# A change to a kernel

A Trainium2 kernel in raw Bass. Each change is traced through the code before it is run; then its result is given, and at the end why.

## The inputs

From the reference program:

~~~python
D_MODEL = 1024
BATCH = 1
SEQ = 256
DEPTH = 1
RET_HEADS = 8
RET_HEAD_DIM = 64
RET_WIDTH = RET_HEADS * RET_HEAD_DIM
RET_CHUNK = 128
MLA_HEADS = 8
MLA_NOPE_DIM = 64
MLA_ROPE_DIM = 32
MLA_V_DIM = 64
MLA_Q_RANK = 256
MLA_KV_RANK = 128
MLA_WIDTH = MLA_HEADS * MLA_V_DIM
MIX_WIDTH = RET_WIDTH + MLA_WIDTH
IN_WIDTH = 4 * RET_WIDTH + MLA_Q_RANK + MLA_KV_RANK + MLA_ROPE_DIM
D_FF = 2816
CONV_WIDTH = 3
Q_BLOCK = 128
ROPE_BASE = 10000.0
EPS = 1e-6
ATTN_GROUPS = ((128, 1), (512, 4), (2048, 16))
ATTN_HEADS_PER_GROUP = 8
ATTN_HEAD_DIM = 64
ATTN_BLOCK = 128
N_ATTN_HEADS = len(ATTN_GROUPS) * ATTN_HEADS_PER_GROUP
ATTN_QKV_WIDTH = 3 * N_ATTN_HEADS * ATTN_HEAD_DIM
ATTN_OUT = ATTN_HEADS_PER_GROUP * ATTN_HEAD_DIM
GLA_HEADS = 4
GLA_DK = D_MODEL // 2
GLA_DV = D_MODEL
GLA_HK = GLA_DK // GLA_HEADS
GLA_HV = GLA_DV // GLA_HEADS
GLA_GATE_RANK = 16
GLA_TAU = 16.0
GLA_CHUNK = 64
D_FF_2 = 4 * D_MODEL
N_BRANCHES = 2
D_IN = sum(_IN_SIZES)
def setup_inputs(seed=0):
    out = dict(first_inputs(seed))
    for name, value in second_inputs(seed + 1).items():
        if name != "x":
            out[name + "_2"] = value
    return out
def setup_inputs(seed=0):
    import zlib
    import numpy as np
    out = dict(_drawn_inputs(seed))
    spreads = {}
    factors = {'ret_gn_w': 5.306,
     'mla_q_norm_w': 8.0,
     'mla_kv_norm_w': 8.0,
     'ffn_norm_w': 3.346,
     'conv_b': 6.606,
     'norm1_g_2': 3.893,
     'attn_q_norm_g_2': 8.0,
     'attn_k_norm_g_2': 8.0,
     'gla_gate_bias_2': 4.11,
     'gla_out_norm_g_2': 8.0,
     'branch_gate_bias_2': 4.026,
     'norm2_g_2': 3.252}
    for name, (base, spread) in spreads.items():
        noise = np.random.default_rng([zlib.crc32(name.encode()), seed]).standard_normal(out[name].shape)
        drawn = base * np.exp(spread * noise) if base else spread * noise
        out[name] = __import__('jax').numpy.asarray(drawn.astype(out[name].dtype))
    for name, factor in factors.items():
        out[name] = (out[name] * factor).astype(out[name].dtype)
    return out
~~~

## The kernel

This version passes the check below. Parts that the changes do not touch are left out, as marked.

~~~python
from collections import namedtuple
from contextlib import ExitStack
import numpy as np
import concourse.bass as bass
from concourse import mybir
P = 128
F32 = mybir.dt.float32
F32R = mybir.dt.float32r
I32 = mybir.dt.int32
ALU = mybir.AluOpType
ACT = mybir.ActivationFunctionType
AX = mybir.AxisListType
TOKENS, D = 256, 1024
TT = TOKENS // P
KT = D // P
EPS = 1e-6
RAW, RING = 3, 4
HALF = 1024
RH, RD = 8, 64
RW = RH * RD
MH, NOPE, PE_D, MV = 8, 64, 32, 64
QK = NOPE + PE_D
# ... lines 23 to 25 left out
AH, AG, AD = 8, 3, 64
DIL = (1, 4, 16)
GH, GK, GV = 4, 128, 256
# ... lines 29 to 39 left out
VEC = {}
# ... lines 41 to 57 left out
def constants():
# ... lines 59 to 72 left out
    for a in range(TT):
        keys = (a + 1) * P
        d = a * P + i[:, None] - np.arange(keys)[None, :]
        for g, dil in enumerate(DIL):
            ok = (d >= 0) & (d % dil == 0) & (d <= P * dil)
            at = C_DIL + 3 * P * a + g * keys
            t[:, at:at + keys] = np.where(ok, 0.0, NEG)
# ... lines 80 to 83 left out
    t[:, C_LEVEL + LEVELS * P:C_END] = np.eye(P)
    return t
M_FF1 = 16
M_IN2 = M_FF1 + 3 * CH1
# ... lines 88 to 90 left out
M_BR = M_GATE + 8
M_OUT2 = M_BR + 6
M_FF2 = M_OUT2 + 4
# ... lines 94 to 100 stand in the diff
MAGIC = 1.5 * 2 ** 23
ROOT_GUESS = 0x5F3759DF
def slab_table(w):
# ... lines 104 to 107 left out
    w_in, w_in_2 = w.w_in[0], w.w_in_2[0]
    one = chunk(w_in, 2048, 2464) + chunk(w_in, 0, 512) + chunk(w_in, 512, 1024)
    one += [(rows(w.w_uq[0], 0, 2, 0, 768), 768, 0), (rows(w.w_ukv[0], 0, 1, 0, 1024), 512, 0)]
    one += chunk(w_in, 1024, 1536) + chunk(w_in, 1536, 2048)
    mixer = chunk(w.w_out[0], 0, 512) + chunk(w.w_out[0], 512, 1024)
    one += [mixer[n] for n in (0, 2, 1, 3)]
    assert len(one) == M_FF1
    two = chunk(w_in_2, GQ0, GQ0 + 512) + chunk(w_in_2, GK0, GK0 + 512)
    two += [(rows(w_in_2, 0, KT, GA0, GA0 + 16), 64, 0)]
    two += chunk(w_in_2, GV0, GV0 + 512) + chunk(w_in_2, GV0 + 512, GV0 + 1024)
    for g in range(AG):
        for part in range(3):
            two += chunk(w_in_2, part * AW + g * 512, part * AW + g * 512 + 512)
    for c in (GR0, GR0 + 512):
        two += chunk(w_in_2, c, c + 512)
    for c in range(GG0, GG0 + 2048, 256):
        two += [(rows(w_in_2, 0, KT, c, c + 256), HALF, 256)]
    for c in (0, 512):
        two += [(rows(w.w_attn_branch_2[0], 0, 4, c, c + 512), HALF, 512)]
        two += [(rows(w.w_gla_branch_2[0], 0, KT, q, q + 256), HALF, 256) for q in (c, c + 256)]
# ... lines 128 to 130 left out
    return {**dict(enumerate(one)), **{M_IN2 + n: t for n, t in enumerate(two)}}
def ffn_columns(m):
    if m < M_IN2:
# ... lines 134 to 140 stand in the diff
    "trig_arg trig latent_scaled latents_turned latents_hi latents_lo "
    "mla_q_ready mla_k_ready mla_q_turned mla_k_turned mla_qT mla_kT mla_scores mla_masked mla_max mla_exp "
    "mla_turned mla_pt mla_pv mla_o "
    "ret_roped ret_q_turned ret_k_turned ret_qT ret_kT ret_scores ret_masked ret_o_head ret_copied "
# ... lines 145 to 155 left out
def two_blocks_kernel(nc, w, consts, out):
    with ExitStack() as ctx:
# ... lines 158 to 160 left out
        raw = sb("raw", [P, RAW, 2 * HALF])
        w_hi = sb("w_hi", [P, RING, HALF], F32R)
        w_lo = sb("w_lo", [P, RING, HALF], F32R)
        h_hi = sb("h_hi", [P, KT, TOKENS], F32R)
        h_lo = sb("h_lo", [P, KT, TOKENS], F32R)
# ... lines 166 to 171 left out
        heads_newton = sb("heads_newton", [P, 2, 16])
        st = sb("stats", [P, 96])
        arena = sb("arena", [P, 26016])
# ... lines 175 to 180 stand in the diff
        def area(at, *dims):
            n = 1
            for d in dims:
                n *= d
            v = arena[:, at:at + n]
            if len(dims) == 2:
                return v.rearrange("p (a b) -> p a b", b=dims[1])
            if len(dims) == 3:
                return v.rearrange("p (a b c) -> p a b c", b=dims[1], c=dims[2])
            if len(dims) == 4:
                return v.rearrange("p (a b c d) -> p a b c d", b=dims[1], c=dims[2], d=dims[3])
            return v
        def column(name, k=0):
            r = VEC[name][0] + k
            return vec[:, r:r + 1]
        def flat(v):
            return v.rearrange("p a b -> p (a b)")
        def raw_half(r, half, size, cols):
            if not cols:
                return raw[:, r, half * size:(half + 1) * size]
            c = cols // 2
            return raw[:, r, 0:2 * size].rearrange("p (k c) -> p k c", c=cols)[:, :, half * c:(half + 1) * c]
        def pair(c, width=512):
            return bank[:, 2 * (c % 2):2 * (c % 2) + 2, 0:width]
        xn = area(0, TT, D)
        proj = area(4096, TT, 2464)
        causal = area(9024, 3 * P)
        decay = area(9408, RH, 3 * P)
        q_tok = area(12480, TT, MH, QK)
        k_tok = area(14016, TT, MH, QK)
        kv = area(15552, TT, MH, NOPE + MV)
        mqT = area(17600, MH, TOKENS)
        mkT = area(19648, MH, TOKENS)
        rqT = area(21696, RH // 2, TOKENS)
        rkT = area(22720, RH // 2, TOKENS)
# ... lines 216 to 221 stand in the diff
        pos_i = area(25664, TT)
        pos_f = area(25666, TT)
        invf = area(25668, 48)
# ... lines 225 to 264 left out
        def _(sp):
            def load_slab(slot, m, dst, src):
                if not isinstance(m, int) or m >= RAW:
                    sp.wait_ge(s.lo_done, m * 2 - 2 * RAW + 2)
                sp.dma_start(dst, src).then_inc(raw_in[slot], 16)
            def load(m):
                src = table[m][0]
                _, k, c = src.shape
                load_slab(m % RAW, m, raw[:, m % RAW, 0:k * c].rearrange("p (k c) -> p k c", c=c), src)
            def load_ffn(m0, i, src):
# ... lines 275 to 290 stand in the diff
            load_ffn(M_FF1, None, up[:, :, 0:256])
            load_ffn(M_FF1 + 1, None, up[:, :, FF1:FF1 + 256])
            with sp.Fori(0, CH1 // 2) as i:
                for e in range(2):
                    m = M_FF1 + 2 + 3 * e
# ... lines 296 to 299 left out
            load(M_IN2)
            sp.wait_ge(s.mm_done, 2 * M_FF1)
            sp.dma_start(fw, w.final_norm_w.rearrange("(o d) -> o d", o=1).to_broadcast([P, D])).then_inc(s.fw_in, 16)
            sp.dma_start(gate_up[0:16, :], w.gla_gate_up_2[0]).then_inc(s.gate_up_in, 16)
            sp.dma_start(levels, consts[:, C_LEVEL:C_END].rearrange("p (l c) -> p l c", c=P)).then_inc(s.levels_in, 16)
            for m in range(M_IN2 + 1, M_IN2 + 5):
                load(m)
            sp.wait_ge(s.x_added, 1)
            sp.dma_start(dil, consts[:, C_DIL:C_LEVEL]).then_inc(s.dil_in, 16)
# ... lines 309 to 319 left out
            for a in range(TT):
                sp.wait_ge(s.x_added, 2 + a)
                sp.dma_start(out[0].rearrange("(a p) d -> a p d", p=P)[a], x[:, a, :]).then_inc(s.out_stored, 16)
            sp.wait_ge(s.out_stored, 16 * TT)
        @block.gpsimd
        def _(gp):
            steps = 0
            def link(ins):
                nonlocal steps
                steps += 1
                ins.then_inc(s.pool_chain, 1)
                gp.wait_ge(s.pool_chain, steps)
# ... lines 332 to 343 left out
        def _(pe):
# ... lines 345 to 348 left out
            LAST = "last"
# ... lines 350 to 376 left out
            def chunk_rows(n, c, width, lhs, ready=None, halves=(0, 1, 2, 3), kn=2, free=None):
                if halves == LAST:
                    last_halves(n + 2, width, (4, 6), kn, lhs, [[(pair(c, width)[:, a], 0, width)] for a in range(TT)],
                                ready)
                    return
                for e in halves:
                    if e == 0:
                        pe.wait_ge(acc_free[c % 2], c // 2 if free is None else free)
                    half_rows(n + e, width, kn * e, kn, lhs, [[(pair(c, width)[:, a], 0, width)] for a in range(TT)],
                              e == 0, e == KT // kn - 1, ready)
# ... lines 387 to 398 left out
            def turn_x(src, added, banks=(4, 5, 6, 7)):
                for a in range(TT):
                    added(a)
                    for k in range(KT):
                        ins = turn(bank[:, banks[k // 2], k % 2 * TOKENS + a * P:k % 2 * TOKENS + (a + 1) * P],
                                   src[:, a, k * P:(k + 1) * P])
                        if a == 1 and k % 2 == 1:
                            ins.then_inc(s.x_turned, 1)
# ... lines 407 to 414 left out
                    if k % 2 == 1 or k == count - 1:
                        ins.then_inc(done, 1)
# ... lines 417 to 430 stand in the diff
                half_rows(12 + k, 768, k, 1, al, [[(bank[:, UQ_BANKS[a], :], 0, 512),
                                                   (bank[:, UQ_BANKS[a] + 1, 0:256], 512, 768)] for a in range(TT)],
# ... lines 433 to 436 left out
            chunk_rows(16, 7, 512, h, halves=(0, 1), free=2)
            pe.wait_ge(s.acc_free1, 3)
# ... lines 439 to 446 stand in the diff
            for hd in range(MH):
                for a in range(TT):
                    at = hd % 2 * TOKENS + a * P
                    ins = turn(bank[0:QK, 4 + hd // 2, at:at + P], q_tok[:, a, hd, :])
                if hd % 2:
                    ins.then_inc(s.mla_q_turned, 1)
            chunk_rows(20, 8, 512, h, halves=(0,))
            pe.wait_ge(s.mla_k_ready, 1)
            for hd in range(MH):
                if hd % 2 == 0:
                    pe.wait_ge(s.mla_qT, hd // 2 + 1)
                for a in range(TT):
                    at = hd % 2 * TOKENS + a * P
                    ins = turn(bank[0:QK, 4 + hd // 2, at:at + P], k_tok[:, a, hd, :])
                if hd % 2:
                    ins.then_inc(s.mla_k_turned, 1)
            chunk_rows(20, 8, 512, h, halves=(1,))
# ... lines 464 to 505 left out
            pe.wait_ge(s.ret_masked, RH)
# ... lines 507 to 531 left out
            pe.wait_ge(s.mla_masked, MH)
# ... lines 533 to 535 left out
            for c in range(2):
                chunk_rows(26 + 2 * c, C_OUT + c, 512, al,
                           lambda k: pe.wait_ge(s.mixed_lo, k // 2 + 1) if k % 2 == 0 else None,
                           halves=(2, 3) if c == 0 else LAST)
            turn_x(xn, lambda a: pe.wait_ge(s.x_scaled, a + 1))
# ... lines 541 to 570 left out
            turn_x(x, lambda a: pe.wait_ge(s.x_tiles, 2 + a), IN2_BANKS)
# ... lines 572 to 591 left out
            pe.wait_ge(s.gate_up_in, 16)
# ... lines 593 to 720 left out
            turn_x(x, lambda a: pe.wait_ge(s.x_tiles, 4) if a == 0 else pe.wait_ge(s.acc_free0, 19))
# ... lines 722 to 740 left out
        def _(act):
            chain = [0]
            def link(ins):
                chain[0] += 1
                ins.then_inc(s.act_chain, 1)
# ... lines 746 to 753 stand in the diff
                dst = w_hi[:, n % RING, 0:size]
                if cols:
                    dst = dst.rearrange("p (k c) -> p k c", c=cols // 2)
                nc.scalar.copy(dst, raw_half(m % RAW, half, size, cols)).then_inc(s.hi_done, 1)
            def hi(*ns, i=None):
                for n in ns:
                    _, size, cols = table[n // 2] if n // 2 in table else (None, HALF, ffn_columns(n // 2))
                    split_hi(n, size, cols, i)
            def evacuate(dst, src, c, mm, func=ACT.Copy, rms=None):
                act.wait_ge(s.mm_done, mm)
                if rms is None:
                    ins = nc.scalar.activation(dst, src, func)
                else:
                    for a in range(TT):
                        ins = nc.scalar.activation(dst[:, a], src[:, a], func, scale=st[:, rms + a:rms + a + 1])
                ins.then_inc(acc_free[c % 2], 1)
            def mean_squares():
                for a in range(TT):
                    ins = nc.scalar.activation(xn[:, a, :], x[:, a, :], ACT.Square, scale=D ** -0.5,
                                               accum_out=st[:, a:a + 1])
                ins.then_inc(s.ssq, 1)
            def turned_hi(dst, at, count, turned, before, gain, done, banks=(4, 5, 6, 7)):
                for k in range(count):
                    if k % 2 == 0:
                        act.wait_ge(turned, before + k // 2 + 1)
                    ins = nc.scalar.activation(dst[:, at + k, :], bank[:, banks[k // 2], k % 2 * 256:k % 2 * 256 + 256],
                                               ACT.Copy, scale=gain(k))
# ... lines 781 to 792 stand in the diff
            for a in range(TT):
                nc.scalar.activation(xn[:, a, 0:QR], proj[:, a, 2048:2304], ACT.Square, scale=QR ** -0.5,
                                     accum_out=st[:, 4 + a:5 + a])
            for a in range(TT):
# ... lines 797 to 809 stand in the diff
                evacuate(q_tok[:, a].rearrange("p h c -> p (h c)"),
                         flat(bank[:, UQ_BANKS[a]:UQ_BANKS[a] + 2, :])[:, 0:MH * QK], 3 + a, 14)
            hi(18)
            for a in range(TT):
                evacuate(kv[:, a].rearrange("p h c -> p (h c)"), flat(bank[:, UKV_BANKS[a]:UKV_BANKS[a] + 2, :]), 5 + a, 16)
            hi(19, 20, 21)
            for b in range(2):
                act.wait_ge(s.ret_q_turned, b + 1)
                nc.scalar.copy(flat(rqT[:, 2 * b:2 * b + 2, :]), bank[:, 4 + b, :]).then_inc(s.ret_qT, 1)
            hi(22, 23)
            evacuate(proj[:, :, 1024:1536], pair(7), 7, 20, rms=2)
            for r in range(4):
                act.wait_ge(s.mla_q_turned, r + 1)
                nc.scalar.activation(flat(mqT[0:QK, 2 * r:2 * r + 2, :]), bank[0:QK, 4 + r, :], ACT.Copy,
                                     scale=QK ** -0.5).then_inc(s.mla_qT, 1)
            hi(24, 25, 26, 27)
            evacuate(proj[:, :, 1536:2048], pair(8), 8, 24, ACT.Silu, rms=2)
            nc.scalar.activation(st[:, 95:96], column("ones"), ACT.Exp)
            act.wait_ge(s.ret_o_head, RH)
            nc.scalar.copy(proj[:, :, 0:512], bank[:, 6:8, :]).then_inc(s.ret_copied, 1)
            for hd in range(MH + 1):
                if hd == 2:
                    act.wait_ge(s.ret_centred, 1)
                    nc.scalar.activation(xn[:, :, 0:512], proj[:, :, 0:512], ACT.Square,
                                         scale=RD ** -0.5).then_inc(s.ret_sq, 1)
# ... lines 835 to 844 left out
                if hd >= 1:
# ... lines 846 to 848 left out
                    nc.scalar.copy(pT[:, (hd - 1) % 2, :], bank[:, 6, 0:3 * P]).then_inc(s.mla_pt, 1)
# ... lines 850 to 852 left out
            turned_hi(a_hi, 4, 4, s.mixed_turned, 2, lambda k: column("ones", k), s.mixed_hi)
# ... lines 854 to 856 left out
            for half in range(2):
                for a in range(TT):
                    if half == 1:
                        act.wait_ge((s.x_tiles, s.acc_free0)[a], (1, 6)[a])
                    cols = slice(half * 512, half * 512 + 512)
                    at = a + 10 * half
                    ins = nc.scalar.activation(xn[:, a, cols], x[:, a, cols], ACT.Square, scale=D ** -0.5,
# ... lines 864 to 870 stand in the diff
                    bias, scale = VEC["conv_b"][0] + t, CW2 + t
                    ins = nc.scalar.activation(
# ... lines 873 to 875 left out
                        scale=vec[:, bass.ds(j * 2 + scale, 1)] if not isinstance(j, int) else
                        vec[:, 2 * j + scale:2 * j + scale + 1])
                ins.then_inc(s.taps, 1)
            def ff1_chunk(j, e, mm, split1, split2, split3):
# ... lines 880 to 888 left out
                nc.scalar.copy(flat(a_hi[:, 2 * e:2 * e + 2, :]), act1[:, e, :]).then_inc(s.act_hi_done, 1)
                split3()
            n1 = 2 * M_FF1
# ... lines 892 to 898 left out
            ff1_chunk(CH1 - 2, 1, b + 6, lambda: hi(b + 8, b + 9), lambda: hi(b + 10, b + 11), lambda: hi(b + 12, b + 13))
            ff1_chunk(CH1 - 1, 0, b + 12, lambda: hi(b + 14, b + 15), lambda: hi(b + 16, b + 17),
# ... lines 901 to 907 stand in the diff
            mean_squares()
            hi(n2 + 6, n2 + 7)
            act.wait_ge(s.inverse_rms, 2)
            evacuate(gqk[:, 0], pair(C_GLA), C_GLA, n2 + 4, rms=8)
            hi(n2 + 8, n2 + 9, n2 + 10, n2 + 11)
            evacuate(gqk[:, 1], pair(C_GLA + 1), C_GLA + 1, n2 + 8, rms=8)
            hi(n2 + 12, n2 + 13)
            evacuate(ga, pair(C_GLA + 2, 16), C_GLA + 2, n2 + 10, rms=8)
            hi(n2 + 14, n2 + 15, n2 + 16, n2 + 17)
            evacuate(gv[:, :, 0:512], pair(C_GLA + 3), C_GLA + 3, n2 + 14, rms=8)
            act.wait_ge(s.gla_turned, 2)
            nc.scalar.activation(gqT.rearrange("p (b h) t -> p b (h t)", b=2), bank[:, 4:6, :], ACT.Copy,
                                 scale=GK ** -0.5).then_inc(s.gla_qT, 1)
            hi(n2 + 18, n2 + 19, n2 + 20, n2 + 21)
            evacuate(gv[:, :, 512:1024], pair(C_GLA + 4), C_GLA + 4, n2 + 18, rms=8)
# ... lines 923 to 932 left out
            def level_decay(t):
                act.wait_ge(s.gla_diff, t + 1)
                link(nc.scalar.activation(z, z, ACT.Abs))
                nc.scalar.activation(z, z, ACT.Exp, scale=-1.0 / 16).then_inc(s.gla_e, 1)
            def heads_out(t):
# ... lines 938 to 940 left out
                nc.scalar.activation(dst.rearrange("p (b k) t -> p b (k t)", b=2), bank[:, 6:8, :], ACT.Copy,
                                     scale=column(("attn_q_norm_g_2", "attn_k_norm_g_2")[t % 3])).then_inc(s.att_T, 1)
            for t in range(3 * AG + 2):
# ... lines 944 to 949 left out
                else:
                    dst = av[:, :, g * 512:g * 512 + 512] if part == 2 else a_tok[:, part]
                    evacuate(dst, pair(C_ATT + t), C_ATT + t, n + 4, rms=8)
                    if part < 2:
# ... lines 954 to 958 left out
                        nc.scalar.activation(asq, a_tok[:, part], ACT.Square, scale=AD ** -0.5).then_inc(
# ... lines 960 to 964 left out
            for a in range(TT):
                act.wait_ge(s.gla_o, a + 1)
                nc.scalar.copy(go[:, a, :], flat(bank[:, 4 + 2 * a:6 + 2 * a, :])).then_inc(s.gla_go, 1)
# ... lines 968 to 983 left out
            def weights_back(u, part):
# ... lines 985 to 988 left out
                nc.scalar.copy(ppT[:, u % 2, 3 * P * part:3 * P * (part + 1)], bank[:, 6, 0:3 * P]).then_inc(s.att_pt, 1)
# ... lines 990 to 1001 left out
            turned_hi(a_hi, 4, 4, s.go_turned, 0, lambda k: column("gla_out_norm_g_2", k % 2), s.go_hi)
            turned_hi(a_hi, 0, 4, s.oa_turned, 0, lambda k: 1.0, s.oa_hi, (6, 7))
            turned_hi(a_hi, 8, 4, s.go_turned, 2, lambda k: column("gla_out_norm_g_2", k % 2), s.go_hi)
            n = 2 * M_BR
            def mixed_hi(q):
                act.wait_ge(s.mix_ready, q + 1)
                nc.scalar.copy(flat(h_hi[:, 2 * q:2 * q + 2, :]), mix[:, 0, q % 2, :]).then_inc(s.mix_hi, 1)
# ... lines 1009 to 1014 left out
            hi(n + 10, n + 11, n + 12, n + 13)
            mixed_hi(2)
# ... lines 1017 to 1023 stand in the diff
                nc.scalar.activation(relu2[:, e, :], bank[:, e, :], ACT.Relu).then_inc(s.up_relu, 1)
                split1()
                act.wait_ge(s.up_square, j + 1)
                nc.scalar.copy(flat(a_hi[:, 2 * e:2 * e + 2, :]), square2[:, e, :]).then_inc(s.up_hi, 1)
# ... lines 1028 to 1040 left out
        def _(dve):
            chain = [0]
            def link(ins):
                chain[0] += 1
                ins.then_inc(s.dve_chain, 1)
                dve.wait_ge(s.dve_chain, chain[0])
            def lo(*ns, i=None):
                for n in ns:
                    _, size, cols = table[n // 2] if n // 2 in table else (None, HALF, ffn_columns(n // 2))
                    dve.wait_ge(s.hi_done, n + 1 if i is None else i * 12 + n + 1)
                    dst, h = w_lo[:, n % RING, 0:size], w_hi[:, n % RING, 0:size].bitcast(F32)
                    if cols:
                        dst = dst.rearrange("p (k c) -> p k c", c=cols // 2)
                        h = h.rearrange("p (k c) -> p k c", c=cols // 2)
                    nc.vector.tensor_tensor(dst, raw_half(n // 2 % RAW, n % 2, size, cols), h, ALU.subtract).then_inc(
                        s.lo_done, 1)
# ... lines 1057 to 1060 left out
            def inverse_root(v, src=None, done=None, count=None):
# ... lines 1062 to 1064 left out
                for step in range(3):
                    link(nc.vector.scalar_tensor_tensor(t, y, -0.5, v, ALU.mult, ALU.mult))
                    link(nc.vector.tensor_tensor(t, t, y, ALU.mult))
                    ins = nc.vector.scalar_tensor_tensor(y if step < 2 else v, t, 1.5, y, ALU.add, ALU.mult)
                    if step < 2 or done is None:
                        link(ins)
# ... lines 1071 to 1076 left out
            def turned_lo(dst, dst_hi, at, count, hi_done, before, gain, done, banks=(4, 5, 6, 7)):
                for k in range(count):
                    if k % 2 == 0:
                        dve.wait_ge(hi_done, before + k // 2 + 1)
                    ins = nc.vector.scalar_tensor_tensor(
                        dst[:, at + k, :], bank[:, banks[k // 2], k % 2 * 256:k % 2 * 256 + 256], gain(k),
# ... lines 1083 to 1122 stand in the diff
                for t in range(2):
                    ins = nc.vector.tensor_scalar(angle[:, t, a, :], invf, pos_f[:, a:a + 1], None, ALU.mult)
            link(ins)
            for t, turn_ in enumerate((0.25, 0.0)):
                ins = nc.vector.tensor_scalar(turns[:, t], angle[:, t], 0.15915494309189535, turn_, ALU.mult, ALU.add)
            link(ins)
# ... lines 1129 to 1158 stand in the diff
                ins = nc.vector.tensor_copy(k_tok[:, a, :, 0:NOPE], kv[:, a, :, 0:NOPE])
            ins.then_inc(s.mla_k_ready, 1)
            lo(20, 21)
# ... lines 1162 to 1165 left out
            for r in range(4):
                dve.wait_ge(s.mla_k_turned, r + 1)
                nc.vector.tensor_copy(flat(mkT[0:QK, 2 * r:2 * r + 2, :]), bank[0:QK, 4 + r, :]).then_inc(s.mla_kT, 1)
            lo(24)
            dve.wait_ge(s.consts_in, 32)
            for hd in range(RH):
# ... lines 1172 to 1212 left out
            for hd in range(MH):
# ... lines 1214 to 1216 left out
                else:
                    dve.wait_ge(s.ret_o_head, RH - 1 + hd)
                nc.vector.tensor_tensor(sT[:, hd % 2, :], bank[:, 4 + hd % 2, 0:3 * P], causal, ALU.add).then_inc(
# ... lines 1220 to 1237 left out
            turned_lo(a_lo, a_hi, 4, 4, s.mixed_hi, 2, lambda k: column("ones", k), s.mixed_lo)
            lo(31)
            def add_chunk(c, first, mm):
                dve.wait_ge(s.mm_done, mm)
                xc = x[:, :, 512 * (c - first):512 * (c - first) + 512]
                nc.vector.tensor_tensor(xc, pair(c), xc, ALU.add).then_inc(acc_free[c % 2], 1)
            lo(32, 33)
            add_chunk(C_OUT, C_OUT, 30)
            def add_tile(c, first, a, count, done):
                dve.wait_ge((s.tile_done, s.mm_done)[a], count)
                xc = x[:, a, 512 * (c - first):512 * (c - first) + 512]
                nc.vector.tensor_tensor(xc, pair(c)[:, a], xc, ALU.add).then_inc(done, 1)
            add_tile(C_OUT + 1, C_OUT, 0, 1, s.x_tiles)
            add_tile(C_OUT + 1, C_OUT, 1, 32, s.acc_free0)
            dve.wait_ge(s.ssq, 3)
            link(nc.vector.tensor_tensor(st[:, 2:4], st[:, 0:2], st[:, 10:12], ALU.add))
            inverse_root(st[:, 2:4])
            scale_x(0)
            scale_x(1)
            turned_lo(h_lo, h_hi, 0, KT, s.h_hi_done, 4, lambda k: column("ffn_norm_w", k), s.h_lo_done)
            lo(34, 35)
            def tap(j, row):
                return vec[:, 2 * j + row:2 * j + row + 1] if isinstance(j, int) else vec[:, bass.ds(j * 2 + row, 1)]
            def convolve(j, e, v):
                dve.wait_ge(s.taps, j * 2 + v + 1)
                for f in range(2):
                    u, y = bank[:, 2 * e + v, f * 256:f * 256 + 256], conv[:, v, e, f * 256:f * 256 + 256]
                    ins = nc.vector.scalar_tensor_tensor(y[:, 1:256], u[:, 0:255], tap(j, CW1 + 22 * v + f), y[:, 1:256],
                                                         ALU.mult, ALU.add)
                ins.then_inc(s.tap1, 1)
                dve.wait_ge(s.tap1, j * 2 + v + 1)
                for f in range(2):
                    u, y = bank[:, 2 * e + v, f * 256:f * 256 + 256], conv[:, v, e, f * 256:f * 256 + 256]
                    ins = nc.vector.scalar_tensor_tensor(y[:, 2:256], u[:, 0:254], tap(j, CW0 + 22 * v + f), y[:, 2:256],
                                                         ALU.mult, ALU.add)
                ins.then_inc((s.gate_conv, s.val_conv)[v], 1)
            def ff1_chunk(j, e, split1, split2, split3):
# ... lines 1275 to 1282 left out
                nc.vector.tensor_tensor(flat(a_lo[:, 2 * e:2 * e + 2, :]), act1[:, e, :],
                                        flat(a_hi[:, 2 * e:2 * e + 2, :]).bitcast(F32), ALU.subtract).then_inc(
# ... lines 1285 to 1297 left out
            def add_down(nth, mm, done, inverse_ms=None):
                for a in range(TT):
                    dve.wait_ge((s.tile_done, s.mm_done)[a], (nth, mm)[a])
                    y = flat(bank[:, 4 + 2 * a:6 + 2 * a, :])
                    if inverse_ms is None:
                        ins = nc.vector.tensor_tensor(x[:, a, :], y, x[:, a, :], ALU.add)
                    else:
                        ins = nc.vector.scalar_tensor_tensor(x[:, a, :], y, inverse_ms[a], x[:, a, :], ALU.mult, ALU.add)
                    ins.then_inc(done, 1)
            add_down(2, 2 * M_IN2, s.x_tiles)
            turned_lo(h_lo, h_hi, 0, KT, s.h_hi_done, 8, lambda k: column("norm1_g_2", k), s.h_lo_done, IN2_BANKS)
            lo(n2 + 2, n2 + 3)
# ... lines 1310 to 1316 stand in the diff
            lo(n2 + 4, n2 + 5)
            dve.wait_ge(s.ssq, 5)
# ... lines 1319 to 1327 left out
            link(nc.vector.memset(resets, 1.0))
            nc.vector.memset(resets.rearrange("p (n t) -> p n t", t=P)[:, :, 0:1], 0.0)
            dve.wait_ge(s.gla_soft, 1)
            link(nc.vector.scalar_tensor_tensor(z, z, 0.0, soft, ALU.min, ALU.subtract))
            link(nc.vector.tensor_tensor_scan(run, resets, z, 0.0, ALU.mult, ALU.add))
            nc.vector.memset(g_in, 0.0)
            nc.vector.tensor_copy(r_row, bank[:, 4, TOKENS:2 * TOKENS])
            def level_distance(t):
# ... lines 1336 to 1343 left out
                nc.vector.tensor_tensor(d, r, r[:, :, b // 2 - 1:b // 2].to_broadcast([P, GH * TOKENS // b, b]),
                                        ALU.subtract).then_inc(s.gla_diff, 1)
# ... lines 1346 to 1352 left out
            dve.wait_ge(s.levels_in, 16)
            for t in range(3 * AG + 2):
# ... lines 1355 to 1367 left out
                heads = t < 3 * AG and t % 3 < 2
                if heads:
# ... lines 1370 to 1374 left out
                    nc.vector.tensor_reduce(v, asq.rearrange("p a (h c) -> p a h c", c=AD), AX.X,
                                            ALU.add).then_inc(s.att_ms, 1)
# ... lines 1377 to 1407 left out
            dve.wait_ge(s.dil_in, 16)
            for u in range(2 * AH):
# ... lines 1410 to 1415 left out
                nc.vector.tensor_tensor(p[:, u % 2, 0:keys], src, dil[:, 3 * P * a:3 * P * a + keys],
                                        ALU.add).then_inc(s.att_masked, 1)
# ... lines 1418 to 1445 left out
            def mixed(q, mm):
# ... lines 1447 to 1453 left out
                nc.vector.tensor_tensor(mix[:, 0, q % 2, :], mix[:, 0, q % 2, :], mix[:, 1, q % 2, :],
                                        ALU.add).then_inc(s.mix_ready, 1)
                dve.wait_ge(s.mix_hi, q + 1)
                nc.vector.tensor_tensor(flat(h_lo[:, 2 * q:2 * q + 2, :]), mix[:, 0, q % 2, :],
                                        flat(h_hi[:, 2 * q:2 * q + 2, :]).bitcast(F32), ALU.subtract).then_inc(s.mix_lo, 1)
# ... lines 1459 to 1467 left out
            lo(*range(n + 16, n + 20))
            add_chunk(C_OUT2, C_OUT2, 2 * M_OUT2 + 4)
            lo(n + 20, n + 21)
            add_tile(C_OUT2 + 1, C_OUT2, 0, 3, s.x_tiles)
            add_tile(C_OUT2 + 1, C_OUT2, 1, 2 * M_OUT2 + 8, s.acc_free0)
            turned_lo(h_lo, h_hi, 0, KT, s.h_hi_done, 12, lambda k: column("norm2_g_2", k), s.h_lo_done)
            lo(n + 22, n + 23)
            dve.wait_ge(s.ssq, 6)
            link(nc.vector.tensor_scalar(st[:, 2:4], st[:, 0:2], EPS, None, ALU.add))
            nc.vector.reciprocal(st[:, 2:4], st[:, 2:4])
            def ff2_chunk(j, e, split1, split2):
# ... lines 1479 to 1483 left out
                nc.vector.tensor_tensor(flat(a_lo[:, 2 * e:2 * e + 2, :]), square2[:, e, :],
                                        flat(a_hi[:, 2 * e:2 * e + 2, :]).bitcast(F32), ALU.subtract).then_inc(
# ... lines 1486 to 1498 left out
def kernel(**inputs):
# ... lines 1500 to 1502 left out
    arrays, aps = {}, {}
    vectors = {name: np.asarray(inputs[name]).reshape(-1) for name in VEC if name != "ones"}
# ... lines 1505 to 1511 stand in the diff
        arrays[f"in_{name}"] = a
        aps[name] = nc.dram_tensor(f"in_{name}", a.shape, mybir.dt.from_np(a.dtype), kind="ExternalInput").ap()
# ... lines 1514 to 1519 left out
~~~

## The check

Each version is built for the chip and then run in the instruction-level simulator with its race detector on. The run must end, and the outputs must be finite and agree with the reference within bounds. A version can fail by a data race, a semaphore race, a deadlock, NaN or inf, wrong values, a read of memory that it has not written, or a refusal by the build. The simulator fills memory that was never written with NaN and refuses most reads of bytes that still belong to an earlier tile.

## Change 1, to the kernel above

~~~diff
--- before.py
+++ after.py
@@ -94,7 +94,7 @@
 M_END = M_FF2 + 2 * CH2
 C_OUT, C_GLA, C_ATT, C_R = 9, 11, 16, 25
 C_GATE, C_BR, C_OUT2 = 27, 31, 35
-PARTS = ("x", "positions", "w_in", "w_uq", "w_ukv", "w_out", "w_up", "w_down", "final_norm_w", "w_in_2",
+PARTS = ("x", "x_turned", "positions", "w_in", "w_uq", "w_ukv", "w_out", "w_up", "w_down", "final_norm_w", "w_in_2",
          "gla_gate_up_2", "w_attn_branch_2", "w_gla_branch_2", "w_out_2", "w_ff_up_2", "w_ff_down_2", "vectors")
 Parts = namedtuple("Parts", PARTS)
 TWO_PI = (6.28125, 0.0019350051879882812, 3.0199159819e-07)
@@ -134,7 +134,7 @@
         return 0 if m == M_IN2 - 1 or m >= M_FF1 + 2 and (m - M_FF1 - 2) % 3 == 2 else 256
     return 0 if m == M_END - 1 or (m > M_FF2 and (m - M_FF2) % 2 == 0) else 256
 SEMAPHORES = (
-    "x_in ident_in pos_in consts_in vecs_in fw_in gate_up_in levels_in dil_in out_stored "
+    "x_in first_x0 first_x1 first_x2 first_x3 first_w0 first_w1 first_w2 act_warm ident_in pos_in consts_in vecs_in fw_in gate_up_in levels_in dil_in out_stored "
     "hi_done lo_done mm_done acc_free0 acc_free1 "
     "act_chain dve_chain pool_chain "
     "ssq inverse_rms x_scaled x_turned h_hi_done h_lo_done x_added x_tiles tile_done "
@@ -175,6 +175,8 @@
         s = Semaphores(*[ctx.enter_context(nc.semaphore(n)) for n in SEMAPHORES])
         raw_in = [ctx.enter_context(nc.semaphore(f"raw_in{r}")) for r in range(RAW)]
         acc_free = (s.acc_free0, s.acc_free1)
+        first_x = (s.first_x0, s.first_x1, s.first_x2, s.first_x3)
+        first_w = (s.first_w0, s.first_w1, s.first_w2)
         table = slab_table(w)
         IN2_BANKS = (0, 1, 4, 5)
         UQ_BANKS, UKV_BANKS = (2, 4), (6, 0)
@@ -216,6 +218,8 @@
         sT = area(23744, 2, 3 * P)
         pT = area(24512, 2, 3 * P)
         rope_tmp = area(0, 2, RH * RD // 2)
+        gain0 = area(17600, KT)
+        xT = area(17600 + KT, KT, TOKENS)
         r_row = area(2048, TOKENS)
         angle = area(25280, 2, TT, 48)
         turns = area(25472, 2, TT, 48)
@@ -275,16 +279,24 @@
                 m = m0 if i is None else i * 6 + m0
                 k = src.shape[1]
                 load_slab(m0 % RAW, m, raw[:, m0 % RAW, :].rearrange("p (k c) -> p k c", k=k), src)
+            for q in range(4):
+                at = 0 if q == 0 else KT + 2 * q * TOKENS
+                end = KT + 2 * (q + 1) * TOKENS
+                sp.dma_start(arena[:, 17600 + at:17600 + end], w.x_turned[:, at:end]).then_inc(first_x[q], 16)
+                sp.dma_start(raw[:, q // 2, q % 2 * 832:q % 2 * 832 + 832].rearrange("p (k c) -> p k c", c=416),
+                             table[q // 2][0][:, q % 2 * 2:q % 2 * 2 + 2]).then_inc(raw_in[1] if q == 3 else first_w[q], 16)
+            load(2)
+            sp.dma_start(x[:], w.x[0].rearrange("(a p) d -> p a d", p=P)).then_inc(s.x_in, 16)
+            load(3)
             sp.dma_start(ident[:], consts[:, C_IDENT:C_IDENT + P]).then_inc(s.ident_in, 16)
-            sp.dma_start(x[:], w.x[0].rearrange("(a p) d -> p a d", p=P)).then_inc(s.x_in, 16)
-            load(0)
-            load(1)
             sp.dma_start(pos_i.bitcast(I32), w.positions).then_inc(s.pos_in, 16)
             sp.dma_start(invf, consts[:, C_INVF:C_INVF + 48]).then_inc(s.pos_in, 16)
-            load(2)
+            load(4)
+            load(5)
+            load(6)
             sp.dma_start(causal, consts[:, C_CAUSAL:C_CAUSAL + 3 * P]).then_inc(s.consts_in, 16)
             sp.dma_start(decay, consts[:, C_DECAY:C_DIL].rearrange("p (h c) -> p h c", h=RH)).then_inc(s.consts_in, 16)
-            for m in range(3, M_FF1):
+            for m in range(7, M_FF1):
                 load(m)
             up = w.w_up[0].rearrange("(k p) c -> p k c", p=P)
             down = w.w_down[0].rearrange("(n k p) c -> n p k c", k=2, p=P)
@@ -417,14 +429,14 @@
             h, al = (h_hi, h_lo), (a_hi, a_lo)
             def h_ready(norm):
                 return lambda k: pe.wait_ge(s.h_lo_done, 4 * norm + k // 2 + 1) if k % 2 == 0 else None
-            pe.wait_ge(s.ident_in, 16)
-            turn_x(x, lambda a: pe.wait_ge(s.x_in, 16))
             ready = h_ready(0)
             chunk_rows(0, 0, 416, h, ready)
             chunk_rows(4, 1, 512, h)
+            chunk_rows(8, 2, 512, h, halves=(0, 1))
+            pe.wait_ge(s.ident_in, 16)
             pe.wait_ge(s.latent_scaled, 1)
             turn_tiles(3, lambda a, k: proj[:, a, 2048 + k * P:2176 + k * P], s.latents_turned)
-            chunk_rows(8, 2, 512, h)
+            chunk_rows(8, 2, 512, h, halves=(2, 3))
             pe.wait_ge(s.latents_lo, 2)
             pe.wait_ge(s.acc_free1, 1)
             for k in range(2):
@@ -439,8 +451,10 @@
             pe.wait_ge(s.acc_free0, 3)
             pe.wait_ge(s.ret_roped, 1)
             turn_tiles(4, lambda a, k: proj[:, a, k * P:(k + 1) * P], s.ret_q_turned, (4, 5))
+            chunk_rows(16, 7, 512, h, halves=(2,))
+            pe.wait_ge(s.ret_roped, 2)
             turn_tiles(4, lambda a, k: proj[:, a, 512 + k * P:640 + k * P], s.ret_k_turned, (6, 7))
-            chunk_rows(16, 7, 512, h, halves=(2, 3))
+            chunk_rows(16, 7, 512, h, halves=(3,))
             pe.wait_ge(s.mla_q_ready, 1)
             pe.wait_ge(s.ret_qT, 2)
             pe.wait_ge(s.ret_kT, 2)
@@ -746,8 +760,10 @@
                 act.wait_ge(s.act_chain, chain[0])
             def split_hi(n, size, cols, i=None):
                 m, half = n // 2, n % 2
-                if half == 0:
-                    landed = 16 * (m // RAW + 1)
+                if n < 3:
+                    act.wait_ge(first_w[n], 16)
+                elif half == 0 or n == 3:
+                    landed = 16 * (m // RAW + (m % RAW > 0))
                     act.wait_ge(raw_in[m % RAW], landed if i is None else i * 32 + landed)
                 if i is not None or n >= RING:
                     act.wait_ge(s.mm_done, n - RING + 1 if i is None else i * 12 + n - RING + 1)
@@ -781,12 +797,19 @@
                     if k % 2 == 1 or k == count - 1:
                         ins.then_inc(done, 1)
             nc.scalar.dma_start(vec[:], w.vectors).then_inc(s.vecs_in, 16)
-            hi(0)
-            act.wait_ge(s.vecs_in, 16)
-            turned_hi(h_hi, 0, KT, s.x_turned, 0, lambda k: column("attn_norm_w", k), s.h_hi_done)
-            hi(1, 2, 3)
+            act.wait_ge(s.act_warm, 1)
+            nc.scalar.copy(st[:, 95:96], st[:, 94:95])
+            for q in range(4):
+                if q > 0:
+                    act.wait_ge(first_x[q], 16)
+                    for k in (2 * q, 2 * q + 1):
+                        ins = nc.scalar.activation(h_hi[:, k, :], xT[:, k, :], ACT.Copy, scale=gain0[:, k:k + 1])
+                    ins.then_inc(s.h_hi_done, 1)
+                hi(q)
+            hi(4, 5)
+            act.wait_ge(s.x_in, 16)
             mean_squares()
-            hi(4, 5, 6, 7)
+            hi(6, 7)
             act.wait_ge(s.inverse_rms, 1)
             evacuate(proj[:, :, 2048:2464], pair(0, 416), 0, 4, rms=2)
             act.wait_ge(s.acc_free0, 1)
@@ -797,13 +820,15 @@
                 ins = nc.scalar.activation(xn[:, a, QR:QR + KVR], proj[:, a, 2304:2432], ACT.Square,
                                            scale=KVR ** -0.5, accum_out=st[:, 6 + a:7 + a])
             ins.then_inc(s.ssq, 1)
-            hi(8, 9, 10, 11)
+            hi(8, 9, 10)
+            evacuate(proj[:, :, 0:512], pair(1), 1, 8, rms=2)
+            hi(11)
             turned_hi(a_hi, 0, 3, s.latents_turned, 0,
                       lambda k: column("mla_q_norm_w", k) if k < 2 else column("mla_kv_norm_w"), s.latents_hi)
-            evacuate(proj[:, :, 0:512], pair(1), 1, 8, rms=2)
+            hi(12)
             act.wait_ge(s.trig_arg, 1)
             nc.scalar.activation(angle, angle, ACT.Sin).then_inc(s.trig, 1)
-            hi(12, 13, 14, 15)
+            hi(13, 14, 15)
             evacuate(proj[:, :, 512:1024], pair(2), 2, 12, rms=2)
             hi(16, 17)
             for a in range(TT):
@@ -864,7 +889,7 @@
                                                accum_out=st[:, at:at + 1])
             ins.then_inc(s.ssq, 1)
             hi(34, 35)
-            turned_hi(h_hi, 0, KT, s.x_turned, 4, lambda k: column("ffn_norm_w", k), s.h_hi_done)
+            turned_hi(h_hi, 0, KT, s.x_turned, 0, lambda k: column("ffn_norm_w", k), s.h_hi_done)
             def taps(j, e, v):
                 for f in range(2):
                     t = 22 * v + f
@@ -901,7 +926,7 @@
                       lambda: hi(b + 18, b + 19))
             n2 = 2 * M_IN2
             hi(n2 + 2, n2 + 3)
-            turned_hi(h_hi, 0, KT, s.x_turned, 8, lambda k: column("norm1_g_2", k), s.h_hi_done, IN2_BANKS)
+            turned_hi(h_hi, 0, KT, s.x_turned, 4, lambda k: column("norm1_g_2", k), s.h_hi_done, IN2_BANKS)
             mean_squares()
             hi(n2 + 4, n2 + 5)
             act.wait_ge(s.x_added, 1)
@@ -1017,7 +1042,7 @@
             hi(n + 14, n + 15)
             mixed_hi(3)
             hi(*range(n + 16, n + 24))
-            turned_hi(h_hi, 0, KT, s.x_turned, 12, lambda k: column("norm2_g_2", k), s.h_hi_done)
+            turned_hi(h_hi, 0, KT, s.x_turned, 8, lambda k: column("norm2_g_2", k), s.h_hi_done)
             mean_squares()
             def ff2_chunk(j, e, mm, split1, split2):
                 act.wait_ge(s.mm_done, mm)
@@ -1083,40 +1108,48 @@
                         dst_hi[:, at + k, :].bitcast(F32), ALU.mult, ALU.subtract)
                     if k % 2 == 1 or k == count - 1:
                         ins.then_inc(done, 1)
-            def rotate(t, heads, width, lane):
+            def rotate(t, heads, width, lane, a):
                 half = width // 2
-                for a in range(TT):
-                    x1, x2 = t[:, a, :, 0:half], t[:, a, :, half:width]
-                    cos, sin = [angle[:, f, a, lane:lane + half].rearrange("p (o f) -> p o f", o=1).to_broadcast(
-                        [P, heads, half]) for f in range(2)]
-                    t1, t2 = [rope_tmp[:, f, 0:heads * half].rearrange("p (h f) -> p h f", f=half) for f in range(2)]
-                    nc.vector.tensor_tensor(t1, x1, sin, ALU.mult)
-                    nc.vector.tensor_tensor(t2, x2, sin, ALU.mult)
-                    nc.vector.tensor_tensor(x1, x1, cos, ALU.mult)
-                    link(nc.vector.tensor_tensor(x2, x2, cos, ALU.mult))
-                    nc.vector.tensor_tensor(x1, x1, t2, ALU.subtract)
-                    ins = nc.vector.tensor_tensor(x2, x2, t1, ALU.add)
-                    if a == 0:
-                        link(ins)
-                return ins
-            lo(0)
+                x1, x2 = t[:, a, :, 0:half], t[:, a, :, half:width]
+                cos, sin = [angle[:, f, a, lane:lane + half].rearrange("p (o f) -> p o f", o=1).to_broadcast(
+                    [P, heads, half]) for f in range(2)]
+                t1, t2 = [rope_tmp[:, f, 0:heads * half].rearrange("p (h f) -> p h f", f=half) for f in range(2)]
+                nc.vector.tensor_tensor(t1, x1, sin, ALU.mult)
+                nc.vector.tensor_tensor(t2, x2, sin, ALU.mult)
+                nc.vector.tensor_tensor(x1, x1, cos, ALU.mult)
+                link(nc.vector.tensor_tensor(x2, x2, cos, ALU.mult))
+                nc.vector.tensor_tensor(x1, x1, t2, ALU.subtract)
+                return nc.vector.tensor_tensor(x2, x2, t1, ALU.add)
+            nc.vector.memset(st[:, 94:95], 0.0).then_inc(s.act_warm, 1)
+            for q in range(4):
+                if q == 0:
+                    dve.wait_ge(s.first_x0, 16)
+                    for k in range(2):
+                        ins = nc.vector.tensor_scalar(h_hi[:, k, :], xT[:, k, :], gain0[:, k:k + 1], None, ALU.mult)
+                    ins.then_inc(s.h_hi_done, 1)
+                dve.wait_ge(s.h_hi_done, q + 1)
+                for k in (2 * q, 2 * q + 1):
+                    ins = nc.vector.scalar_tensor_tensor(h_lo[:, k, :], xT[:, k, :], gain0[:, k:k + 1],
+                                                         h_hi[:, k, :].bitcast(F32), ALU.mult, ALU.subtract)
+                ins.then_inc(s.h_lo_done, 1)
+                lo(q)
             dve.wait_ge(s.vecs_in, 16)
             fn, n1g = VEC["final_norm_w"][0], VEC["norm1_g_2"][0]
             nc.vector.tensor_tensor(vec[:, n1g:n1g + KT], vec[:, n1g:n1g + KT], vec[:, fn:fn + KT], ALU.mult)
             nc.vector.tensor_scalar(column("attn_q_norm_g_2"), column("attn_q_norm_g_2"), AD ** -0.5, None, ALU.mult)
-            turned_lo(h_lo, h_hi, 0, KT, s.h_hi_done, 0, lambda k: column("attn_norm_w", k), s.h_lo_done)
-            lo(1, 2, 3)
+            lo(4, 5)
             dve.wait_ge(s.ssq, 1)
             inverse_root(st[:, 2:4], st[:, 0:2], s.inverse_rms, 1)
-            lo(4, 5, 6, 7)
+            lo(6, 7)
             dve.wait_ge(s.ssq, 2)
             inverse_root(st[:, 4:8])
+            lo(8)
             for a in range(TT):
                 nc.vector.tensor_scalar(proj[:, a, 2048:2304], proj[:, a, 2048:2304], st[:, 4 + a:5 + a], None, ALU.mult)
                 ins = nc.vector.tensor_scalar(proj[:, a, 2304:2432], proj[:, a, 2304:2432], st[:, 6 + a:7 + a], None,
                                               ALU.mult)
             ins.then_inc(s.latent_scaled, 1)
-            lo(8, 9)
+            lo(9)
             dve.wait_ge(s.pos_in, 32)
             link(nc.vector.tensor_copy(pos_f, pos_i.bitcast(I32)))
             for a in range(TT):
@@ -1129,30 +1162,41 @@
             angle_f, turns_f = area(25280, 4 * 48), area(25472, 4 * 48)
             link(nc.vector.tensor_scalar(turns_f, turns_f, MAGIC, None, ALU.add))
             link(nc.vector.tensor_scalar(turns_f, turns_f, MAGIC, None, ALU.subtract))
+            lo(10)
             for part in TWO_PI:
                 link(nc.vector.scalar_tensor_tensor(angle_f, turns_f, -part, angle_f, ALU.mult, ALU.add))
             link(nc.vector.tensor_scalar(angle[:, 0], angle[:, 0], 1.5707963267948966, None, ALU.add))
             nc.vector.tensor_scalar(angle_f, angle_f, 3.1415925, -3.1415925, ALU.min, ALU.max).then_inc(s.trig_arg, 1)
-            lo(10, 11)
+            lo(11)
             turned_lo(a_lo, a_hi, 0, 3, s.latents_hi, 0,
                       lambda k: column("mla_q_norm_w", k) if k < 2 else column("mla_kv_norm_w"), s.latents_lo)
-            lo(12, 13)
+            lo(12)
             dve.wait_ge(s.trig, 1)
-            link(rotate(proj[:, :, 2432:2464].rearrange("p a (h c) -> p a h c", h=1), 1, PE_D, 32))
+            key_pe = proj[:, :, 2432:2464].rearrange("p a (h c) -> p a h c", h=1)
+            link(rotate(key_pe, 1, PE_D, 32, 0))
+            link(rotate(key_pe, 1, PE_D, 32, 1))
+            lo(13)
             for a in range(TT):
                 nc.vector.tensor_copy(k_tok[:, a, :, NOPE:QK], proj[:, a, 2432:2464].rearrange(
                     "p (o c) -> p o c", o=1).to_broadcast([P, MH, PE_D]))
-            lo(14, 15)
+            lo(14)
+            ret_q, ret_k = [proj[:, :, c:c + 512].rearrange("p a (h c) -> p a h c", c=RD) for c in (0, 512)]
             dve.wait_ge(s.acc_free1, 1)
-            link(rotate(proj[:, :, 0:512].rearrange("p a (h c) -> p a h c", c=RD), RH, RD, 0))
-            lo(16, 17)
+            link(rotate(ret_q, RH, RD, 0, 0))
+            lo(15, 16)
+            rotate(ret_q, RH, RD, 0, 1).then_inc(s.ret_roped, 1)
+            lo(17)
+            dve.wait_ge(s.ret_roped, 1)
             dve.wait_ge(s.acc_free0, 2)
-            rotate(proj[:, :, 512:1024].rearrange("p a (h c) -> p a h c", c=RD), RH, RD, 0).then_inc(s.ret_roped, 1)
+            link(rotate(ret_k, RH, RD, 0, 0))
+            lo(18)
+            rotate(ret_k, RH, RD, 0, 1).then_inc(s.ret_roped, 1)
             dve.wait_ge(s.acc_free1, 2)
             dve.wait_ge(s.acc_free0, 3)
-            dve.wait_ge(s.ret_roped, 1)
-            rotate(q_tok[:, :, :, NOPE:QK], MH, PE_D, 32).then_inc(s.mla_q_ready, 1)
-            lo(18, 19)
+            dve.wait_ge(s.ret_roped, 2)
+            link(rotate(q_tok[:, :, :, NOPE:QK], MH, PE_D, 32, 0))
+            lo(19)
+            rotate(q_tok[:, :, :, NOPE:QK], MH, PE_D, 32, 1).then_inc(s.mla_q_ready, 1)
             dve.wait_ge(s.acc_free1, 3)
             dve.wait_ge(s.acc_free0, 4)
             for a in range(TT):
@@ -1310,7 +1354,7 @@
             dve.wait_ge(s.ssq, 4)
             inverse_root(st[:, 2:4], st[:, 0:2])
             dve.wait_ge(s.fw_in, 16)
-            dve.wait_ge(s.x_turned, 12)
+            dve.wait_ge(s.x_turned, 8)
             for a in range(TT):
                 ins = nc.vector.scalar_tensor_tensor(x[:, a, :], x[:, a, :], st[:, 2 + a:3 + a], fw, ALU.mult, ALU.mult)
             ins.then_inc(s.x_added, 1)
@@ -1505,7 +1549,9 @@
     vectors["ones"] = np.ones(4 * P, np.float32)
     for name in ("attn_q_norm_g_2", "attn_k_norm_g_2"):
         vectors[name] = np.tile(vectors[name], 2)
-    laid_out = {"positions": np.asarray(inputs["positions"]).reshape(TT, P).T,
+    turned = np.asarray(inputs["x"])[0].T.reshape(KT, P, TOKENS).transpose(1, 0, 2).reshape(P, KT * TOKENS)
+    laid_out = {"x_turned": np.concatenate([vectors["attn_norm_w"].reshape(KT, P).T, turned], axis=1),
+                "positions": np.asarray(inputs["positions"]).reshape(TT, P).T,
                 "vectors": np.concatenate([vectors[name].reshape(-1, P) for name in VEC]).T}
     for name in PARTS:
         a = np.ascontiguousarray(laid_out.get(name, inputs.get(name)))
~~~

### Trace

1. The diff, in order.
 - PARTS and `laid_out` gain `x_turned`, 8 gain columns plus 8×256 token columns.
 - SEMAPHORES gains `first_x0..3`, `first_w0..2` and `act_warm`.
 - New views: `gain0 = area(17600, KT)` and `xT = area(17608, KT, TOKENS)`.
 - SP sends four pieces of `x_turned` and four half-slabs, then slabs 2 to 6 interleaved with `x`, `ident` and positions.
 - PE drops the first `turn_x`, splits chunk 2 around the latents turn, and splits chunk 7 around the ret_k turn.
 - `split_hi` has new landing counts.
 - ACT starts with a warm-up, builds `h_hi` for q = 1..3, and moves some splits and one evacuation.
 - `x_turned` bases fall by 4.
 - DVE builds `h_hi` for q = 0, all of `h_lo`, and uses `rotate` per token tile.

2. Shapes of the first DMAs. q=0 gives at=0, end=520; q=1 520 to 1032; q=3 1544 to 2056. The input is 8+2048 = 2056 columns, so it is covered exactly. The half-slabs write `raw[:, q // 2, q % 2 * 832 ...]`, 832 = 2×416, which is what `raw_half` reads for size 832. The shapes agree.

3. Does the new landing formula still match? `raw_in[1]` gets 16 from q=3 and 16 from slab 4; `raw_in[0]` first gets 16 from slab 3. n=3: `16 * (0 + 1)` = 16 on slot 1. m=2: 16. m=3: `16 * (1 + 0)` = 16. m=4: 32, m=5: 32, m=6: 32 on slot 0 from slabs 3 and 6. In the loops, six slabs per trip put 32 on each slot, the printed `i * 32`. The counts hold.

4. Can SP jam? `load(3)` waits `lo_done` >= 2, `load(4)` 4, `load(5)` 6, `load(6)` 8. lo(6) and lo(7) need ssq 1 (`x_in`, issued before load(3)) and `mm_done` >= 3 and 4, the first PE chunk, which no longer needs `ident`. Nothing before lo(7) needs positions or constants. `load(7)` waits 10; lo(8) and lo(9) need only ssq 2 and the evacuation of chunk 0. SP proceeds.

5. Can the later reorder jam? hi(11) needs `mm_done` 8, hi(12) needs 9, from half 8 of chunk 2, which PE issues before the latents turn. hi(13) needs 10, from half 9 with lo(9). lo(15,16) needs hi(16) at `mm_done` 13, which follows lo(12) and `latents_lo`. PE's half 18 needs lo(18), which precedes the second ret_k rotation, and PE waits `ret_roped` 2 only after that half. lo(19) needs hi(19) at `mm_done` 16. No cycle shows; lines around the UKV matmul are left out.

6. Removed waits. ACT loses `act.wait_ge(s.vecs_in, 16)`, yet later reads `column("mla_q_norm_w", k)`. That read follows `latents_turned`, which follows `latent_scaled`, incremented by DVE after its own `vecs_in` wait. The chain covers it. The first `turn_x` goes with its 4 increments of `x_turned`; ACT bases become 0, 4, 8 and DVE's wait 8, so they fit.

7. Arena overlap. `xT` occupies 17608 to 19656, over `mqT` and the first 8 columns of `mkT`. ACT writes `mqT` after `mla_q_turned`, which depends on `mla_q_ready` from DVE, long after DVE's last `xT` read and after ACT's own. `mkT` is written later still. That overlap is ordered.

8. Rotation scratch. Each half ends with `link(...)` or with a `ret_roped` increment that DVE waits for before the next `rotate`; the last q_tok half increments `mla_q_ready` with no later rotation printed. The scratch reuse is covered.

9. Who orders `gain0` before ACT reads it? It lies in columns 0 to 7, written only by the q=0 DMA, whose completion is `first_x[0]`. ACT does:
 `if q > 0: act.wait_ge(first_x[q], 16)` then `scale=gain0[:, k:k + 1]`.
 At q=0 ACT runs only `hi(0)`, waiting `first_w[0]`. Its earlier waits: `act_warm`, incremented by DVE's memset before DVE waits `first_x0`. For q=1 the waits are thus `act_warm`, `first_w0`, `first_x1`. None carries `first_x0`. The only `first_x0` wait is `dve.wait_ge(s.first_x0, 16)`, and ACT waits for no DVE result after it before reading columns 2 and 3 of `gain0`.

10. Does the queue close it? Both pieces are issued from SP in order. The Trainium skill's DMA page says completion is not FIFO per issuing engine, and a later DMA's full semaphore says nothing certain about all parts of an earlier one; the completion semaphore is the ordering available. So `first_x1` at 16 does not prove that `gain0` landed. ACT's read at q=1 and the q=0 DMA's write are unordered accesses to the same SBUF bytes. The same holds at q=2 and q=3 unless another edge appears; `hi(1)` to `hi(3)` add only `first_w` and `raw_in` waits.

11. `h_hi_done` now has two writers. DVE increments once for q=0; ACT increments for q=1..3 without waiting for DVE. DVE then waits `s.h_hi_done, q + 1` = 1. ACT's q=1 increment could meet that wait while DVE's own `tensor_scalar` into `h_hi[:, 0:2]` is still in the pipe, so the following subtract may read stale data; the skill's VectorE page denies that program order makes a same-engine read-after-write safe. This is a semaphore race as well. In a usual run DVE's increment lands first, and ACT's rival increment comes only after ACT's activation that reads `gain0`.

12. Weighing. Counts, slots, shapes and overlaps hold up. Two faults remain in the opening: the uncovered `gain0` read on ACT, and the shared `h_hi_done`. Both are structural, present on every schedule. ACT's read comes before its own competing increment, so the data race is the likelier first report, with the semaphore race close behind. The expected result is failure by a data race on `gain0`.

Verdict before the run: it fails with a data race (chance of passing: 13 in 100).

### Result

The version failed with a semaphore race.

~~~text
SemaphoreRace: Activation (I-4737) increments semaphore 130:h_hi_done from 1 to 2 and is not ordered after DVE (I-5941)'s wait for it >= 1, which can be met by DVE (I-5939) (incremented it to 1) and also by this update: on hardware the wait may pass after either.
~~~

## Trying a fix

Step 11 found this: ACT's `h_hi` increment (I-4737, 1 to 2) can rival DVE's (I-5939) for DVE's wait I-5941, >= 1. A wait on ACT must follow DVE's increment; it also carries `first_x0`, mending the unordered `gain0` read of step 9.

~~~diff
--- before.py
+++ after.py
@@ -802,4 +802,5 @@
             for q in range(4):
                 if q > 0:
+                    act.wait_ge(s.h_hi_done, q)
                     act.wait_ge(first_x[q], 16)
                     for k in (2 * q, 2 * q + 1):
~~~

At q = 1 ACT now starts after DVE's increment to 1, so its own increments follow the one that DVE's wait counted, and `gain0` has landed. Counts stay at four. DVE's increment needs only `first_x0`, so no cycle arises in the opening. What remains is a fault hidden behind this stop, likely in the reordered waits around chunks 2 and 7 or in left-out lines; their printed order traces clean. Chance of passing: 84 in 100.

The patched version passed the check.

The run confirms that ACT's wait orders its increments after the one that DVE counted; the patched version was not run on a chip. The patch cures the race. "A wait on ACT must follow" is too strong: a separate semaphore for DVE's pair would do. "Unordered `gain0` read" is false: `first_x1` covers it. ACT's q = 1 pair loses its overlap with DVE's q = 0 pair; the waits at q = 2 and 3 add needless order.

## Why change 1 failed

The deciding rule is general to waits for at least a count: an increment that the wait did not count is safe when it is ordered after the wait or after the increments that the wait counted, and races when it is ordered after neither and could meet the wait in place of one that the wait counted. Before the change `turned_hi` on ACT was the only producer of these first counts, so queue order among its increments protected DVE's waits.

Harm on a chip is unclear: on the VectorE page that step 11 names, one intervening DVE op removed the measured staleness, and each `h_hi` tile of the q = 0 pair has one between its write and its read.

The trace in hindsight. Step 12 ranked "the data race is the likelier first report" above the semaphore race. That rested on step 10, "does not prove that `gain0` landed", which was wrong, and the try repeated it. The Trainium skill's DMA page says each engine's semaphore increment lands only after every earlier write from that engine. Both `x_turned` pieces span 128 partitions, so by the page's rule each uses all 16 engines, and `first_x1` at 16 covers the earlier `gain0` write. So step 12's "Two faults remain in the opening" is wrong too: of the two, only the shared `h_hi_done` is a fault. The page's warning concerns a later DMA on fewer engines. The patched version adds a path from `first_x0` to ACT, so its pass neither proves nor refutes this. The printed `[P, ...]` shapes and that paragraph would have shown it.

Step 4 also says lo(8) and lo(9) "need only ssq 2 and the evacuation of chunk 0"; through hi(8) and hi(9) they also need `mm_done` 5 and 6 and slab 4.

To carry over. When a change gives a counting semaphore a second producing engine, check for each wait whether the other engine's unordered increment could meet it. Before calling a read behind a later DMA's semaphore unordered, compare which engines the two DMAs use.
